# Reordering the last shared-expert blocks around the start of the first routed expert on the tensor and scalar engines

A Trainium2 kernel in raw Bass, reviewed for correctness before it was run.

## The reference

~~~python
import math
import jax, jax.numpy as jnp
from jax import lax
import numpy as np
D_MODEL = 1024
BATCH = 1
SEQ = 512
DEPTH = 1
CHUNK = 64
QBLOCK = 128
A_HEADS = 8
A_HEAD_DIM = 64
A_WIDTH = A_HEADS * A_HEAD_DIM
KV_RANK = 128
IDX_HEADS = 8
IDX_DIM = 64
IDX_TOPK_MAX = 256
IDX_W_SCALE = (IDX_HEADS ** -0.5) * (IDX_DIM ** -0.5)
ATTN_SCALE = A_HEAD_DIM ** -0.5
NUM_BUCKETS = 32
MAX_DISTANCE = 128
B_HEADS = 4
B_KEY_DIM = 128
B_VAL_DIM = 128
B_WIDTH = B_HEADS * B_VAL_DIM
B_FDIM = B_HEADS * B_KEY_DIM
COL_AQ = A_WIDTH
COL_CKV = KV_RANK
COL_IQ = IDX_HEADS * IDX_DIM
COL_IK = IDX_DIM
COL_IW = IDX_HEADS
COL_HQ = B_FDIM
COL_HF = B_FDIM
COL_HI = B_WIDTH
COL_HG = B_WIDTH
IN_WIDTH = COL_AQ + COL_CKV + COL_IQ + COL_IK + COL_IW + COL_HQ + COL_HF + COL_HI + COL_HG
SPLIT_POINTS = (
    COL_AQ,
    COL_AQ + COL_CKV,
    COL_AQ + COL_CKV + COL_IQ,
    COL_AQ + COL_CKV + COL_IQ + COL_IK,
    COL_AQ + COL_CKV + COL_IQ + COL_IK + COL_IW,
    COL_AQ + COL_CKV + COL_IQ + COL_IK + COL_IW + COL_HQ,
    COL_AQ + COL_CKV + COL_IQ + COL_IK + COL_IW + COL_HQ + COL_HF,
    COL_AQ + COL_CKV + COL_IQ + COL_IK + COL_IW + COL_HQ + COL_HF + COL_HI,
)
N_EXPERTS = 64
TOP_K = 8
N_GROUPS = 8
TOPK_GROUPS = 4
EXPERT_DIM = 256
SHARED_DIM = 256
ROUTED_SCALE = 2.5
MOE_BLOCK = 512
DEEPNORM_ALPHA = (2 * DEPTH) ** 0.25
DEEPNORM_BETA = (8 * DEPTH) ** -0.25
kernel_name = "hybrid_dsa_hgrn2_moe_deepnorm_adaln"
def _layernorm(x, g, b, eps=1e-5):
    xf = x.astype(jnp.float32)
    mu = jnp.mean(xf, -1, keepdims=True)
    var = jnp.mean(jnp.square(xf - mu), -1, keepdims=True)
    return ((xf - mu) * lax.rsqrt(var + eps) * g + b).astype(x.dtype)
def _rmsnorm(x, g, eps=1e-6):
    xf = x.astype(jnp.float32)
    return (xf * lax.rsqrt(jnp.mean(xf * xf, -1, keepdims=True) + eps) * g).astype(x.dtype)
def _t5_bucket(rel):
    nb = NUM_BUCKETS // 2
    max_exact = nb // 2
    ret = jnp.where(rel > 0, nb, 0)
    n = jnp.abs(rel)
    nf = jnp.maximum(n, 1).astype(jnp.float32)
    large = max_exact + (jnp.log(nf / max_exact) / math.log(MAX_DISTANCE / max_exact)
                         * (nb - max_exact)).astype(jnp.int32)
    large = jnp.minimum(large, nb - 1)
    return ret + jnp.where(n < max_exact, n, large)
def _dsa_attention(q, c_kv, iq, ik, iw, w_uk, w_uv, rel_bias):
    B, S = q.shape[0], q.shape[1]
    n_blk = S // QBLOCK
    k_sel = min(IDX_TOPK_MAX, S // 4)
    q_lat = jnp.einsum('bshd,hdr->bshr', q, w_uk)
    key_pos = jnp.arange(S, dtype=jnp.int32)
    def blocks(a):
        return a.reshape((B, n_blk, QBLOCK) + a.shape[2:]).swapaxes(0, 1)
    def one_block(args):
        j, qb, iqb, iwb = args
        q_pos = j * QBLOCK + jnp.arange(QBLOCK, dtype=jnp.int32)
        limit = (q_pos // CHUNK + 1) * CHUNK
        rel = jax.nn.relu(jnp.einsum('bthd,bsd->bths', iqb, ik))
        idx_score = jnp.einsum('bth,bths->bts', iwb, rel).astype(jnp.float32)
        admissible = key_pos[None, :] < limit[:, None]
        idx_score = jnp.where(admissible[None], idx_score, -jnp.inf)
        _, sel = lax.top_k(idx_score, k_sel)
        valid = sel < limit[None, :, None]
        c_sel = jax.vmap(lambda cc, ii: cc[ii])(c_kv, sel)
        bias = rel_bias[_t5_bucket(sel - q_pos[None, :, None])]
        logits = (jnp.einsum('bthr,btkr->bthk', qb, c_sel).astype(jnp.float32) * ATTN_SCALE
                  + jnp.transpose(bias, (0, 1, 3, 2)).astype(jnp.float32))
        logits = jnp.where(valid[:, :, None, :], logits, -jnp.inf)
        p = jax.nn.softmax(logits, axis=-1).astype(c_sel.dtype)
        o_lat = jnp.einsum('bthk,btkr->bthr', p, c_sel)
        return jnp.einsum('bthr,hre->bthe', o_lat, w_uv).reshape(B, QBLOCK, A_WIDTH)
    out = lax.map(one_block, (jnp.arange(n_blk, dtype=jnp.int32), blocks(q_lat), blocks(iq), blocks(iw)))
    return out.swapaxes(0, 1).reshape(B, S, A_WIDTH)
def _chunked_gla(q, k, v, logf):
    B, S, H, DK = q.shape
    DV = v.shape[-1]
    n = S // CHUNK
    def to_chunks(a):
        return a.reshape(B, n, CHUNK, H, a.shape[-1]).transpose(1, 0, 3, 2, 4)
    causal = jnp.tril(jnp.ones((CHUNK, CHUNK), dtype=bool))
    def step(state, inp):
        qc, kc, vc, gc = inp
        b = jnp.cumsum(gc, axis=2)
        diff = b[:, :, :, None, :] - b[:, :, None, :, :]
        decay = jnp.exp(jnp.where(causal[:, :, None], diff, -jnp.inf))
        att = jnp.einsum('bhtd,bhsd,bhtsd->bhts', qc, kc, decay)
        o = jnp.einsum('bhts,bhsv->bhtv', att, vc) + jnp.einsum('bhtd,bhdv->bhtv', qc * jnp.exp(b), state)
        b_last = b[:, :, -1:, :]
        state = (jnp.exp(b_last[:, :, 0, :])[..., None] * state
                 + jnp.einsum('bhsd,bhsv->bhdv', kc * jnp.exp(b_last - b), vc))
        return state, o
    state0 = jnp.zeros((B, H, DK, DV), jnp.float32)
    _, o = lax.scan(step, state0, (to_chunks(q), to_chunks(k), to_chunks(v), to_chunks(logf)))
    return o.transpose(1, 0, 3, 2, 4).reshape(B, S, H, DV)
def _hgrn2(hq, hf, hi, hg, lb, gnorm_g):
    B, S = hq.shape[0], hq.shape[1]
    q = jax.nn.silu(hq.astype(jnp.float32)).reshape(B, S, B_HEADS, B_KEY_DIM)
    zf = hf.astype(jnp.float32)
    logf = jnp.logaddexp(jnp.log(lb), jnp.log1p(-lb) + jax.nn.log_sigmoid(zf))
    k = (1.0 - jnp.exp(logf)).reshape(B, S, B_HEADS, B_KEY_DIM)
    logf = logf.reshape(B, S, B_HEADS, B_KEY_DIM)
    v = hi.astype(jnp.float32).reshape(B, S, B_HEADS, B_VAL_DIM)
    o = _chunked_gla(q, k, v, logf)
    o = _rmsnorm(o, gnorm_g) * jax.nn.silu(hg.astype(jnp.float32)).reshape(B, S, B_HEADS, B_VAL_DIM)
    return o.reshape(B, S, B_WIDTH).astype(hq.dtype)
def _moe(u, w_router, router_bias, w_gate, w_up, w_down, ws_gate, ws_up, ws_down):
    B, S, D = u.shape
    T = B * S
    t = u.reshape(T, D)
    scores = jax.nn.sigmoid((t @ w_router).astype(jnp.float32))
    sel_scores = scores + router_bias.astype(jnp.float32)
    grp = sel_scores.reshape(T, N_GROUPS, N_EXPERTS // N_GROUPS)
    grp_score = jnp.sum(lax.top_k(grp, 2)[0], axis=-1)
    _, top_g = lax.top_k(grp_score, TOPK_GROUPS)
    g_mask = jnp.any(top_g[..., None] == jnp.arange(N_GROUPS)[None, None, :], axis=1)
    e_mask = jnp.repeat(g_mask, N_EXPERTS // N_GROUPS, axis=1)
    _, top_e = lax.top_k(jnp.where(e_mask, sel_scores, -jnp.inf), TOP_K)
    w = jnp.take_along_axis(scores, top_e, axis=1)
    w = w / jnp.sum(w, -1, keepdims=True) * ROUTED_SCALE
    gates = jnp.zeros((T, N_EXPERTS), jnp.float32).at[jnp.arange(T)[:, None], top_e].set(w)
    n_blk = -(-T // MOE_BLOCK)
    pad = n_blk * MOE_BLOCK - T
    tp = jnp.pad(t, ((0, pad), (0, 0))).reshape(n_blk, MOE_BLOCK, D)
    gp = jnp.pad(gates, ((0, pad), (0, 0))).reshape(n_blk, MOE_BLOCK, N_EXPERTS).astype(t.dtype)
    def expert_block(args):
        xb, gb = args
        h = jax.nn.silu(jnp.einsum('td,edf->tef', xb, w_gate)) * jnp.einsum('td,edf->tef', xb, w_up)
        return jnp.einsum('tef,efd->td', h * gb[:, :, None], w_down)
    routed = lax.map(expert_block, (tp, gp)).reshape(n_blk * MOE_BLOCK, D)[:T]
    shared = (jax.nn.silu(t @ ws_gate) * (t @ ws_up)) @ ws_down
    return (routed + shared).reshape(B, S, D)
def setup_inputs(seed: int = 0) -> dict:
    key = jax.random.key(seed)
    ks = jax.random.split(key, 26)
    L, D = DEPTH, D_MODEL
    nrm = jax.random.normal
    f32 = jnp.float32
    return {
        "x": nrm(ks[0], (BATCH, SEQ, D), f32),
        "c": nrm(ks[1], (BATCH, D), f32),
        "w_ada": nrm(ks[2], (L, D, 6 * D), f32) * (0.1 * D ** -0.5),
        "b_ada": nrm(ks[3], (L, 6 * D), f32) * 0.02,
        "w_in": nrm(ks[4], (L, D, IN_WIDTH), f32) * D ** -0.5,
        "kv_norm_g": 1.0 + 0.02 * nrm(ks[5], (L, KV_RANK), f32),
        "w_uk": nrm(ks[6], (L, A_HEADS, A_HEAD_DIM, KV_RANK), f32) * KV_RANK ** -0.5,
        "w_uv": nrm(ks[7], (L, A_HEADS, KV_RANK, A_HEAD_DIM), f32) * (DEEPNORM_BETA * KV_RANK ** -0.5),
        "rel_bias": nrm(ks[8], (NUM_BUCKETS, A_HEADS), f32) * 0.5,
        "hgrn_lb": nrm(ks[9], (L, B_FDIM), f32),
        "gnorm_g": 1.0 + 0.02 * nrm(ks[10], (L, B_VAL_DIM), f32),
        "w_out": nrm(ks[11], (L, D, D), f32) * (DEEPNORM_BETA * D ** -0.5),
        "ln1_g": 1.0 + 0.02 * nrm(ks[12], (L, D), f32),
        "ln1_b": 0.02 * nrm(ks[13], (L, D), f32),
        "w_router": nrm(ks[14], (L, D, N_EXPERTS), f32) * D ** -0.5,
        "router_bias": 0.01 * nrm(ks[15], (L, N_EXPERTS), f32),
        "w_gate": nrm(ks[16], (L, N_EXPERTS, D, EXPERT_DIM), f32) * D ** -0.5,
        "w_up": nrm(ks[17], (L, N_EXPERTS, D, EXPERT_DIM), f32) * D ** -0.5,
        "w_down": nrm(ks[18], (L, N_EXPERTS, EXPERT_DIM, D), f32) * (DEEPNORM_BETA * EXPERT_DIM ** -0.5),
        "ws_gate": nrm(ks[19], (L, D, SHARED_DIM), f32) * D ** -0.5,
        "ws_up": nrm(ks[20], (L, D, SHARED_DIM), f32) * D ** -0.5,
        "ws_down": nrm(ks[21], (L, SHARED_DIM, D), f32) * (DEEPNORM_BETA * SHARED_DIM ** -0.5),
        "ln2_g": 1.0 + 0.02 * nrm(ks[22], (L, D), f32),
        "ln2_b": 0.02 * nrm(ks[23], (L, D), f32),
    }
def reference(x, c, w_ada, b_ada, w_in, kv_norm_g, w_uk, w_uv, rel_bias, hgrn_lb, gnorm_g, w_out,
              ln1_g, ln1_b, w_router, router_bias, w_gate, w_up, w_down, ws_gate, ws_up, ws_down,
              ln2_g, ln2_b):
    B, S, D = x.shape
    lbs = jnp.cumsum(jax.nn.softmax(hgrn_lb.astype(jnp.float32), axis=0), axis=0)
    lbs = jnp.clip(lbs - lbs[0:1], 0.0, 1.0 - 1e-6)
    cond = jax.nn.silu(c)
    for l in range(DEPTH):
        mod = cond @ w_ada[l] + b_ada[l]
        sh1, sc1, g1, sh2, sc2, g2 = jnp.split(mod, 6, axis=-1)
        u = x * (1.0 + sc1[:, None]) + sh1[:, None]
        z = u @ w_in[l]
        aq, ckv, iq, ik, iw, hq, hf, hi, hg = jnp.split(z, SPLIT_POINTS, axis=-1)
        ya = _dsa_attention(
            aq.reshape(B, S, A_HEADS, A_HEAD_DIM),
            _rmsnorm(ckv, kv_norm_g[l]),
            iq.reshape(B, S, IDX_HEADS, IDX_DIM),
            ik,
            iw * IDX_W_SCALE,
            w_uk[l], w_uv[l], rel_bias)
        yb = _hgrn2(hq, hf, hi, hg, lbs[l], gnorm_g[l])
        y = jnp.concatenate([ya, yb], axis=-1) @ w_out[l]
        x = _layernorm(DEEPNORM_ALPHA * x + (1.0 + g1[:, None]) * y, ln1_g[l], ln1_b[l])
        u = x * (1.0 + sc2[:, None]) + sh2[:, None]
        y = _moe(u, w_router[l], router_bias[l], w_gate[l], w_up[l], w_down[l],
                 ws_gate[l], ws_up[l], ws_down[l])
        x = _layernorm(DEEPNORM_ALPHA * x + (1.0 + g2[:, None]) * y, ln2_g[l], ln2_b[l])
    return x
_drawn_inputs = setup_inputs
def setup_inputs(seed=0):
    import zlib
    import numpy as np
    out = dict(_drawn_inputs(seed))
    spreads = {}
    factors = {'kv_norm_g': 5.013, 'gnorm_g': 2.901, 'ln2_g': 2.823, 'ln2_b': 2.909}
    for name, (base, spread) in spreads.items():
        noise = np.random.default_rng([zlib.crc32(name.encode()), seed]).standard_normal(out[name].shape)
        drawn = base * np.exp(spread * noise) if base else spread * noise
        out[name] = __import__('jax').numpy.asarray(drawn.astype(out[name].dtype))
    for name, factor in factors.items():
        out[name] = (out[name] * factor).astype(out[name].dtype)
    return out
~~~

## The kernel before

This version passed the check below.

Parts that the change does not touch are left out, as marked.

~~~python
from contextlib import ExitStack
import concourse.bass as bass
import numpy as np
from concourse import mybir
F32 = mybir.dt.float32
BF16 = mybir.dt.bfloat16
F32R = mybir.dt.float32r
I32 = mybir.dt.int32
ALU = mybir.AluOpType
ACT = mybir.ActivationFunctionType
AX_X = mybir.AxisListType.X
P = 128
T, D = 512, 1024
NT = T // P
KD = D // P
HA, DA, R = 8, 64, 128
TOPK = 128
HB, DK = 4, 128
NE, ED, NG, TG, EK = 64, 256, 8, 4, 8
KF = ED // P
ALPHA = 2.0 ** 0.25
ATTN_SCALE = DA ** -0.5
IDX_SCALE = (8 ** -0.5) * (64 ** -0.5)
ROUTED_SCALE = 2.5
NEG = -1.0e30
FILL = -3.0e38
TAKEN = -3.4e38
RING = 4
W = 512
NBIAS = 640
LEVELS = [64, 32, 16, 8, 4, 2, 1]
MAXPASS = NT
UNROLL = 4
J3 = 4
OOB = 4096
# ... lines 36 to 39 left out
def bucket_onehot():
    starts = [8, 12, 16, 23, 32, 46, 64, 91]
    out = np.zeros((32, NBIAS), np.float32)
    for m in range(NBIAS):
        rel = m - (T - 1)
        n = abs(rel)
        b = n if n < 8 else 7 + sum(n >= x for x in starts)
        out[b + (16 if rel > 0 else 0), m] = 1.0
    return out
def one_rows():
# ... lines 50 to 52 left out
def build(nc, x, c, w_ada, b_ada, w_in, kv_norm_g, w_uk, w_uv, rel_bias, hgrn_lb, gnorm_g, w_out,
# ... lines 54 to 64 left out
    mods_d = nc.dram_tensor("mod_rows", (8, W), F32).ap()
    vbias_d = nc.dram_tensor("bias_by_position", (HA, P, NBIAS), F32).ap()
    u2_d = nc.dram_tensor("u2_rows", (T, D), F32).ap()
    y_d = nc.dram_tensor("expert_rows", (T * EK + P, D), F32).ap()
    with ExitStack() as ctx:
        def sb(name, shape, dt=F32, at=ctx):
            return at.enter_context(nc.sbuf_tensor(name, shape, dt))
        def sem(name):
            return ctx.enter_context(nc.semaphore(name))
        ps = [ctx.enter_context(nc.psum_tensor(f"ps{i}", [P, 512], F32)) for i in range(8)]
# ... lines 75 to 140 left out
        PT = big1[:].rearrange("p a (h n) -> p a h n", n=P)
# ... lines 142 to 173 left out
        SHARED = 1
# ... lines 175 to 269 left out
        for n, (kind, parts) in enumerate(units):
            filled[n % RING] += 16 * (1 if kind == "ada" else len(parts))
            full_at.append(filled[n % RING])
        z_tiles = [4, 1 + NT, 4, 4, NT, NT, 4]
# ... lines 274 to 276 left out
        ROWS, ROWS_EARLY = 8, 6
        def unit_full(eng, n):
            eng.wait_ge(ring_full[n % RING], full_at[n])
        def unit_free(eng, n):
            if units[n][0] == "ada":
                eng.wait_ge(ada_used, used_before[n][0])
            else:
                eng.wait_ge(z_done, used_before[n][1])
        block_cols = [0, 128, 384, 768]
        NSTEP = NT * HA + 4
        X_BANK = [0, 4, 5, 6, 1, 2, 3, 4]
        QL_ORDER = [4, 5, 6, 7, 3, 0, 1, 2]
# ... lines 289 to 304 left out
        NB = UNROLL * 6
        ON_DVE = (7, 6, 5)
        DIAGS = 12
# ... lines 308 to 359 left out
        BUF = {(t, k): 6 * t + EK - 1 - k for t in range(NT) for k in range(2, EK)}
        BUF.update({(t, k): 2 * t + 1 - k for t in range(NT) for k in range(2)})
        BEFORE = [(0, 4), (1, 4)]
        AFTER = [(0, 3), (0, 2), (2, 4), (1, 3), (1, 2), (2, 3), (2, 2)]
        AFTER += [(t, k) for t in range(NT - 1) for k in (1, 0)]
        AFTER += [(NT - 1, k) for k in (4, 3, 2, 1, 0)]
        ON_PE = BEFORE + AFTER
        PE_DONE = {c: n + 1 for n, c in enumerate(ON_PE)}
        def pair_loaded(eng, t, k):
            eng.wait_ge(yg_loaded[BUF[t, k] // 2], 32 if k >= 2 else 64)
        def row_at(t, k):
            return yg[:, BUF[t, k], :]
# ... lines 372 to 374 left out
        VIRT = NT
# ... lines 376 to 384 left out
        def steps(eng):
            eng.wait_ge(route_ready, 1)
            more = eng.value_load(nit[0:1, 0:1], min_val=0, max_val=(MAXPASS - 1) * NE)
            return eng.snap(more + NE)
        def sync_tail(sp):
            sp.wait_ge(rows_used, ROWS)
            for dst, src in zip(flat_weights(SHARED), (ws_gate[0], ws_up[0], ws_down[0])):
                j = KD if src.shape[0] == D else KF
                sp.dma_start(dst, src.rearrange("(p j) n -> p (j n)", j=j)).then_inc(shared_loaded, 16)
            def load(s, e, parts=range(3)):
                for k in parts:
                    dst, src = flat_weights(s)[k], (wg_v, wu_v, wd_v)[k]
                    sp.dma_start(dst, src[e] if isinstance(e, int) else src[bass.ds(e, 1)].rearrange("o p n -> (o p) n"))\
                        .then_inc(w_full[s] if k == 2 else gu_full[s], 16)
            for t in range(NT):
                if t == NT - 1:
# ... lines 401 to 448 left out
            for t in range(NT):
                if t < NT - 1:
                    sp.wait_ge(row_out, t + 1)
                else:
                    sp.wait_ge(last_out, 1)
                sp.dma_start(out_t[:, t, :], x1[:, t, :]).then_inc(out_stored, 16)
# ... lines 455 to 490 left out
            tail = pool.snap(pool.to_reg(n_steps - UNROLL), min_val=NE - UNROLL, max_val=MAXPASS * NE)
            expert(tail, 0)
            def rows_of(t, k):
                pool.indirect_dma_start(out=row_at(t, k), out_offset=None, in_=y_d[0:T * EK, :],
                                        in_offset=bass.IndirectOffsetOnAxis(ap=slot8i[:, t * EK + k:t * EK + k + 1], axis=0),
                                        bounds_check=last, oob_is_err=False).then_inc(yg_loaded[BUF[t, k] // 2], 16)
            def pairs(t, *high):
                pool.reg_add(last, zero, T * EK - 1)
                for k in high:
                    rows_of(t, k)
                    rows_of(t, k - 1)
            pool.wait_ge(gu_done, n_steps + (VIRT - 3))
            pool.wait_ge(y_stored, 16 * n_steps - 32)
            pairs(0, 7)
            expert(tail, 1)
            pool.wait_ge(gu_done, n_steps + (VIRT - 2))
            pairs(1, 7)
            pool.wait_ge(y_stored, 16 * n_steps)
            pairs(0, 5)
            pairs(1, 5)
            pool.wait_ge(gu_done, n_steps + (VIRT - 1))
            pairs(2, 5, 7)
            pool.wait_ge(y_stored, 16 * n_steps + 32)
            pool.wait_ge(y2_done, n_steps + (VIRT - 2))
            pairs(0, 3)
            pairs(1, 3)
            pool.wait_ge(y2_done, n_steps + (VIRT - 1))
            pairs(2, 3)
            pool.wait_ge(gu_done, n_steps + VIRT)
            pairs(3, 7, 5)
            pool.wait_ge(y2_done, n_steps + VIRT)
            pairs(3, 3)
            pool.wait_ge(y_stored, 16 * n_steps + 64)
            pool.wait_ge(yg_summed, PE_DONE[0, 2])
            pool.wait_ge(yg_added, 5)
            for t in range(NT):
                pairs(t, 1)
            for b_ in range(2):
                pool.wait_ge(gathered[b_], 8 * n_steps)
        def act_tail(act):
            def weights_high(s):
                act.activation(wd_hi[:], flat_weights(s)[2], ACT.Copy).then_inc(wd_hi_ready, 1)
            def gate_up_high(s, loaded, used):
                act.wait_ge(gu_full[s], loaded)
                if used is not None:
                    act.wait_ge(gu_done, used)
                act.activation(gu_hi[:], gate_up_weights(s)[:, :, 0:J3, :], ACT.Copy).then_inc(gu_hi_ready, 1)
            def rows_high(n):
                act.wait_ge(xt2_done, n + 1)
                act.activation(xT_hi[:], ps[2][:, 0:J3 * P].rearrange("p (j n) -> p j n", n=P), ACT.Copy).then_inc(xt2_act, 1)
            act.wait_ge(rout_done, 1)
            act.activation(rt[:, 0, :], ps[6][:, 0:NT * NE], ACT.Exp, scale=-1.0).then_inc(rout_exp, 1)
            def silu_gate(n, u):
                act.wait_ge(gu_done, n + 1)
                if not isinstance(n, int) or n >= 2:
                    act.wait_ge(ht_done, n - 1)
                act.activation(hs[:, u % 2, :], ps[u % 2][:, 0:ED], ACT.Silu).then_inc(silu_ready, 1)
            def turned(n, u):
                act.wait_ge(ht_done, n + 1)
                if not isinstance(n, int) or n >= 2:
                    act.wait_ge(y2_done, n - 1)
                act.activation(hT_hi[:, u % 2, :, :], ps[4][:, 0:ED].rearrange("p (j n) -> p j n", n=P),
                               ACT.Copy).then_inc(ht_ready, 1)
            def shared_out(t):
                act.wait_ge(y2_done, t + 1)
                act.wait_ge(u2_stored[0], 32)
                act.wait_ge(u2_stored[1], 32)
                act.activation(acc[:, t, 0:512], ps[6][:], ACT.Copy).then_inc(y2_left, 1)
                act.activation(acc[:, t, 512:1024], ps[7][:], ACT.Copy).then_inc(y2_right, 1)
            silu_gate(0, 0)
            silu_gate(1, 1)
            turned(0, 0)
            shared_out(0)
            turned(1, 1)
            shared_out(1)
            act.wait_ge(x1_ready, NT)
            gate_up_high(0, 32, None)
            silu_gate(2, 2)
            silu_gate(3, 3)
            turned(2, 2)
            shared_out(2)
            rows_high(0)
            turned(3, 3)
            shared_out(3)
            n_steps = steps(act)
            def expert(i, u, more=True):
                first = isinstance(i, int)
                if not first or u >= 1:
                    act.wait_ge(y2_done, i + (VIRT + u - 1))
                    act.wait_ge(w_full[(u - 1) % UNROLL], 4 * i + (16 if u >= 1 else 0))
                    weights_high((u - 1) % UNROLL)
                    turned(i + (VIRT + u - 1), u - 1)
                silu_gate(i + (VIRT + u), u)
                if more:
                    rows_high(i + (u + 1))
                    gate_up_high((u + 1) % UNROLL, 8 * i + (32 if u < UNROLL - 1 else 64), i + (VIRT + u + 1))
            for u in range(UNROLL):
                expert(0, u)
            with act.Fori(UNROLL, n_steps - UNROLL, UNROLL) as i:
                for u in range(UNROLL):
                    expert(i, u)
            tail = act.snap(act.to_reg(n_steps - UNROLL), min_val=NE - UNROLL, max_val=MAXPASS * NE)
            for u in range(UNROLL):
                expert(tail, u, u < UNROLL - 1)
            def diagonals(first, end):
                for d in range(first, end):
                    if d >= DIAGS:
                        act.wait_ge(yg_summed, d - DIAGS + 1)
                    t, k = ON_PE[d]
                    g = t * EK + k
                    act.activation(diag[:, d % DIAGS, :], ident[:], ACT.Copy, scale=gate8[:, g:g + 1]).then_inc(diag_ready, 1)
            act.wait_ge(gu_done, n_steps + VIRT)
            diagonals(0, len(BEFORE))
            act.wait_ge(y2_done, n_steps + (VIRT - 1))
            act.wait_ge(w_full[UNROLL - 1], 4 * n_steps)
            weights_high(UNROLL - 1)
            turned(n_steps + (VIRT - 1), UNROLL - 1)
            diagonals(len(BEFORE), len(ON_PE))
            for t in range(NT):
                act.wait_ge(r_ready, NT + t + 1)
                act.activation(stat[:, 16 * t + 15:16 * t + 16], stat[:, 16 * t + 14:16 * t + 15],
                               ACT.Sqrt).then_inc(r_std, 1)
                if t < NT - 1:
                    act.wait_ge(scale_ready, t + 1)
                    act.activation(acc[:, t, :], acc[:, t, :], ACT.Identity, scale=stat[:, 16 * t + 14:16 * t + 15],
                                   bias=stat[:, 16 * t + 13:16 * t + 14]).then_inc(normed, 1)
        def pe_tail(pe, turn_u2, router):
            def gate_up(n, u, s, lhs):
                if not isinstance(n, int) or n >= 2:
                    pe.wait_ge(h_ready, n - 1)
                for k, w in enumerate(slot_weights(s)[0:2]):
                    for j in range(KD):
                        mm = pe.matmul(ps[u % 2][:, k * ED:(k + 1) * ED], lhs(j), w[:, j, :],
                                       start=(j == 0), stop=(j == KD - 1))
                mm.then_inc(gu_done, 1)
            def gate_up_split(n, u):
                pe.wait_ge(h_ready, n - 1)
                pe.wait_ge(gu_full[u], n * 8 + (32 - 8 * (VIRT + u)))
                raw = gate_up_weights(u)
                bank = ps[u % 2][:].rearrange("p (k n) -> p k n", n=ED)
                for j in range(J3, KD):
                    pe.matmul(bank, xT_raw[:, j - J3, :], raw[:, :, j, :], start=(j == J3), stop=False)
                pe.wait_ge(xt2_dve, n - VIRT + 1)
                pe.wait_ge(gu_lo_ready, n - VIRT + 1)
                for j in range(J3):
                    for k, (a, w) in enumerate(((xT_hi, gu_hi), (xT_hi, gu_lo[u]), (xT_lo, gu_hi))):
                        mm = pe.matmul(bank, a[:, j, :], w[:, :, j, :], start=False, stop=(j == J3 - 1 and k == 2))
                mm.then_inc(gu_done, 1)
            def turn_h(n, u):
                pe.wait_ge(h_ready, n + 1)
                if not isinstance(n, int) or n >= 1:
                    pe.wait_ge(ht_lo_ready, n)
                for j in range(KF):
                    mm = pe.transpose(ps[4][:, j * P:(j + 1) * P], hs[:, u % 2, j::KF], ident[:])
                mm.then_inc(ht_done, 1)
            def down(n, u, s, weights):
                pe.wait_ge(ht_lo_ready, n + 1)
                pe.wait_ge(wd_ready, weights)
                if not isinstance(n, int) or n >= 1:
                    pe.wait_ge(y2_left, n)
                    pe.wait_ge(y2_right, n)
                hi, lo = (w[:].rearrange("p (j n) -> p j n", j=KF) for w in (wd_hi, wd_lo[s]))
                passes = [(a, w, j) for j in range(KF) for a, w in ((hT_hi, hi), (hT_hi, lo), (hT_lo, hi))]
                for half in range(2):
                    for k, (a, w, j) in enumerate(passes):
                        mm = pe.matmul(ps[6 + half][:], a[:, u % 2, j, :], w[:, j, half * 512:half * 512 + 512],
                                       start=(k == 0), stop=(k == len(passes) - 1))
                mm.then_inc(y2_done, 1)
            def places():
                pe.wait_ge(mask_ready, 1)
                for t in range(NT):
                    for q in range(t):
                        pe.matmul(ps[2][:, t * NE:(t + 1) * NE], onesb[:], maskb[:, q, :], start=(q == 0), stop=False)
                    pe.matmul(ps[2][:, t * NE:(t + 1) * NE], trib[:], maskb[:, t, :], start=(t == 0), stop=True)
                for t in range(NT):
                    mm = pe.matmul(ps[3][:, 0:NE], onesb[:], maskb[:, t, :], start=(t == 0), stop=(t == NT - 1))
                mm.then_inc(pos_done, 1)
            def tokens_of(n, k):
                pe.wait_ge(hot_ready, n + 1)
                if not isinstance(n, int) or n >= 1:
                    pe.wait_ge(idx_ready, n)
                for t in range(NT):
                    mm = pe.matmul(ps[5][:, 0:2], sel1[:, k % 2, t, :], tok[:, t, :], start=(t == 0), stop=(t == NT - 1))
                mm.then_inc(idx_done, 1)
            def turn_rows(buf):
                for k in range(2):
                    for j in range(4):
                        mm = pe.transpose(ps[2 + k][:, j * P:(j + 1) * P], xg[:, buf, 4 * k + j::KD], ident[:])
                mm.then_inc(xt2_done, 1)
            def shared_gate_up(t, first=0, last=2 * KD):
                if first == 0 and t >= 2:
                    pe.wait_ge(h_ready, t - 1)
                for m in range(first, last):
                    k, j = m // KD, m % KD
                    mm = pe.matmul(ps[t % 2][:, k * ED:(k + 1) * ED], u2T[:, j, t * P:(t + 1) * P],
                                   slot_weights(SHARED)[k][:, j, :], start=(j == 0), stop=(j == KD - 1))
                if last == 2 * KD:
                    mm.then_inc(gu_done, 1)
            pe.wait_ge(shared_loaded, 48)
            turn_u2(NT - 1)
            shared_gate_up(0, 0, 4)
            router(NT - 1)
            shared_gate_up(0, 4)
            shared_gate_up(1)
            turn_h(0, 0)
            pe.wait_ge(rout_exp, 1)
            places()
            down(0, 0, SHARED, 1)
            tokens_of(0, 0)
            turn_h(1, 1)
            tokens_of(1, 1)
            down(1, 1, SHARED, 1)
            shared_gate_up(2)
            shared_gate_up(3)
            turn_h(2, 2)
            down(2, 2, SHARED, 1)
            pe.wait_ge(gathered[0], 16)
            turn_rows(0)
            turn_h(3, 3)
            down(3, 3, SHARED, 1)
            n_steps = steps(pe)
            def expert(i, u, ending=False):
                if not ending or u < UNROLL - 2:
                    tokens_of(i + (u + 2), u)
                pe.wait_ge(xt_raw_ready, i + (u + 1))
                gate_up_split(i + (VIRT + u), u)
                if not ending or u < UNROLL - 1:
                    pe.wait_ge(gathered[(u + 1) % 2], 8 * i + 16 * ((u + 1) // 2 + 1))
                    turn_rows((u + 1) % 2)
                if not isinstance(i, int) or u >= 1:
                    down(i + (VIRT + u - 1), u - 1, (u - 1) % UNROLL, i + (u + 1))
                turn_h(i + (VIRT + u), u)
            for u in range(UNROLL):
                expert(0, u)
            with pe.Fori(UNROLL, n_steps - UNROLL, UNROLL) as i:
                for u in range(UNROLL):
                    expert(i, u)
            tail = pe.snap(pe.to_reg(n_steps - UNROLL), min_val=NE - UNROLL, max_val=MAXPASS * NE)
            for u in range(UNROLL):
                expert(tail, u, True)
            def gated(t, k):
                d = PE_DONE[t, k] - 1
                pe.wait_ge(diag_ready, d + 1)
                pair_loaded(pe, t, k)
                for half in range(2):
                    mm = pe.matmul(ps[2 * t + half][:], diag[:, d % DIAGS, :], row_at(t, k)[:, half * 512:half * 512 + 512],
                                   start=(k == 4), stop=(k == 0))
                mm.then_inc(yg_summed, 1)
            pe.wait_ge(xt2_act, n_steps)
            pe.wait_ge(xt2_dve, n_steps)
            pe.wait_ge(idx_ready, n_steps)
            pe.wait_ge(h_ready, n_steps + VIRT)
            for c in BEFORE:
                gated(*c)
            down(n_steps + (VIRT - 1), UNROLL - 1, UNROLL - 1, n_steps + 1)
            for c in AFTER:
                if c == (NT - 1, 4):
                    pe.wait_ge(y2_left, n_steps + VIRT)
                    pe.wait_ge(y2_right, n_steps + VIRT)
                gated(*c)
        def dve_tail(dve, step):
            sc, sel, gs, m_, tmp, tmp2 = (rt[:, k, :] for k in range(6))
            G = NT * NG
            def seq(ins):
                step(ins)
                step.wait()
            def gate_times_up(n, u):
                dve.wait_ge(silu_ready, n + 1)
                dve.tensor_tensor(hs[:, u % 2, :], hs[:, u % 2, :], ps[u % 2][:, ED:2 * ED], ALU.mult).then_inc(h_ready, 1)
            def weights_low(s, n):
                w = flat_weights(s)[2]
                dve.wait_ge(wd_hi_ready, n)
                dve.tensor_tensor(wd_lo[s][:], w, wd_hi[:].bitcast(F32), ALU.subtract).then_inc(wd_ready, 1)
            def gate_up_low(s, n):
                dve.wait_ge(gu_hi_ready, n + 1)
                dve.tensor_tensor(gu_lo[s][:, :, 0:J3, :], gate_up_weights(s)[:, :, 0:J3, :], gu_hi[:].bitcast(F32),
                                  ALU.subtract).then_inc(gu_lo_ready, 1)
            def rows_low(n):
                dve.wait_ge(xt2_done, n + 1)
                dve.tensor_copy(xT_raw, ps[3][:, 0:(KD - J3) * P].rearrange("p (j n) -> p j n", n=P)).then_inc(xt_raw_ready, 1)
                dve.wait_ge(xt_raw_ready, n + 1)
                dve.wait_ge(xt2_act, n + 1)
                dve.tensor_tensor(xT_lo[:], ps[2][:, 0:J3 * P].rearrange("p (j n) -> p j n", n=P), xT_hi[:].bitcast(F32),
                                  ALU.subtract).then_inc(xt2_dve, 1)
            def turned_low(n, u):
                dve.wait_ge(ht_ready, n + 1)
                dve.tensor_tensor(hT_lo[:, u % 2, :, :], ps[4][:, 0:ED].rearrange("p (j n) -> p j n", n=P),
                                  hT_hi[:, u % 2, :, :].bitcast(F32), ALU.subtract).then_inc(ht_lo_ready, 1)
            weights_low(SHARED, 1)
            dve.wait_ge(rout_exp, 1)
            dve.wait_ge(tri8_ready, 2)
            seq(dve.tensor_scalar(sc, sc, 1.0, None, ALU.add))
            seq(dve.reciprocal(sc, sc))
            seq(dve.tensor_tensor(sel.rearrange("p (t e) -> p t e", e=NE), sc.rearrange("p (t e) -> p t e", e=NE),
                                  rbias[:].unsqueeze(1).broadcast_to([P, NT, NE]), ALU.add))
            for g in range(G):
                step(dve.max(grp[:, 8 * g:8 * g + 8], sel[:, 8 * g:8 * g + 8]))
            step.wait()
            seq(dve.tensor_tensor(gs[:, 0:G], grp[:, 0:8 * G:8], grp[:, 1:8 * G:8], ALU.add))
            gate_times_up(0, 0)
            g4 = gs[:, 0:G].rearrange("p (t g) -> p t g", g=NG)
            other = g4.unsqueeze(2).broadcast_to([P, NT, NG, NG])
            this = g4.unsqueeze(3).broadcast_to([P, NT, NG, NG])
            sq = lambda a: a.rearrange("p (t g h) -> p t g h", g=NG, h=NG)
            step(dve.tensor_tensor(sq(tmp), other, this, ALU.is_gt))
            seq(dve.tensor_tensor(sq(tmp2), other, this, ALU.is_equal))
            seq(dve.tensor_tensor(tmp2.rearrange("p (t n) -> p t n", n=NG * NG), tmp2.rearrange("p (t n) -> p t n", n=NG * NG),
                                  tri8[:].unsqueeze(1).broadcast_to([P, NT, NG * NG]), ALU.mult))
            seq(dve.tensor_tensor(tmp, tmp, tmp2, ALU.add))
            seq(dve.tensor_reduce(gs[:, G:2 * G], tmp.rearrange("p (g h) -> p g h", h=NG), AX_X, ALU.add))
            seq(dve.tensor_scalar(gs[:, 2 * G:3 * G], gs[:, G:2 * G], float(TG), None, ALU.is_lt))
            seq(dve.tensor_scalar(gs[:, 3 * G:4 * G], gs[:, 2 * G:3 * G], -1.0, -FILL, ALU.add, ALU.mult))
# ... lines 803 to 819 left out
            SHIFT = 1.0e6
# ... lines 821 to 907 left out
            def shared_plus_x(t):
                if t == 0:
                    step.wait()
                dve.scalar_tensor_tensor(out=acc[:, t, :], in0=x1[:, t, :], scalar=ALPHA, in1=acc[:, t, :],
                                         op0=ALU.mult, op1=ALU.add).then_inc(sum_ready, 1)
            def expert(i, u, more=True, ending=False):
                if not ending or u < UNROLL - 2:
                    indices(i + (u + 2), u + 2)
                if not ending or u < UNROLL - 3:
                    col = slice(u + 3, u + 4) if isinstance(i, int) else bass.ds(i + (u + 3), 1)
                    one_hots(i + (u + 3), posr[:, :, col], u + 1)
                if not isinstance(i, int) or u >= 1:
                    weights_low((u - 1) % UNROLL, i + (u + 1))
                    turned_low(i + (VIRT + u - 1), u - 1)
                if isinstance(i, int) and u == 0:
                    output_slots((2, 3))
                gate_times_up(i + (VIRT + u), u)
                if more:
                    rows_low(i + (u + 1))
                if isinstance(i, int):
                    shared_gated(u)
                elif ending:
                    shared_plus_x(u)
                if more:
                    gate_up_low((u + 1) % UNROLL, i + (u + 1))
                if not isinstance(i, int) or u >= 1:
# ... lines 934 to 989 left out
        def _(sp):
            def load_unit(n):
# ... lines 992 to 994 left out
                if kind == "ada":
                    slot = ring[:, n % RING, :, :].rearrange("p j n -> p (j n)").rearrange("p (j n) -> p j n", n=D)
                    for k, (col, j0, j1) in enumerate(parts):
                        sp.dma_start(slot[:, j0 % 4:j0 % 4 + j1 - j0, :], ada_v[:, j0:j1, col:col + D])\
                            .then_inc(ada_late if k else ring_full[n % RING], 16)
                    return
                src = {"z": win_v, "out": wout_v}[kind]
# ... lines 1002 to 1065 left out
        NCONST = 8
        @block.scalar
        def _(act):
# ... lines 1069 to 1093 left out
            def evac(dst, func=ACT.Identity, src=None, scale=1.0):
                n = zc[0]
                act.wait_ge(z_done, n + 1)
                act.activation(dst, ps[n % 4][:] if src is None else src(ps[n % 4]), func, scale=scale).then_inc(z_evac, 1)
                zc[0] += 1
            for m in range(4):
# ... lines 1100 to 1130 left out
            def decays(l):
                if l < len(LEVELS):
# ... lines 1133 to 1135 left out
                    act.activation(v[:, :, 1, :], v[:, :, 1, :], ACT.Exp).then_inc(dec_ready, 1)
                elif l == len(LEVELS):
                    act.wait_ge(qk_ready, len(LEVELS))
                    act.activation(dec, b_log, ACT.Exp).then_inc(dec_ready, 1)
                else:
                    act.wait_ge(dif_ready, len(LEVELS) + 1)
                    act.activation(dec, dec, ACT.Exp, scale=-1.0).then_inc(dec_ready, 1)
# ... lines 1143 to 1201 left out
            for s in range(NSTEP):
# ... lines 1203 to 1212 left out
                if 0 <= s - 1 < NT * HA:
                    n = s - 1
                    b, h = n // HA, n % HA
                    act.wait_ge(pt_done, n + 1)
                    if b >= 1 and h % 4 == 0:
                        act.wait_ge(ot_done, 2 * b - 1 + h // 4)
                    act.activation(PT[:, 0:b + 1, h, :],
                                   ps[2 + n % 2][:, 0:P * (b + 1)].rearrange("p (k n) -> p k n", n=P),
                                   ACT.Copy).then_inc(pt_ready, 1)
                if s >= 2 and (s - 2) % 4 == 3 and s - 2 < NT * HA:
                    g = (s - 2) // 4
                    act.wait_ge(ot_done, g + 1)
                    if g >= 2:
                        act.wait_ge(y_done, g - 1)
                    act.activation(oT[:, g % 2, :], ps[4 + g % 2][:], ACT.Copy).then_inc(ot_ready, 1)
                if s >= 4 and (s - 4) % 8 == 7 and s - 4 < NT * HA:
                    b = (s - 4) // 8
                    act.wait_ge(yat_done, b + 1)
# ... lines 1231 to 1242 left out
            act.wait_ge(u2_ready, NT)
            act.activation(wd_hi[:], flat_weights(SHARED)[2], ACT.Copy).then_inc(wd_hi_ready, 1)
            act_tail(act)
        @block.tensor
        def _(pe):
# ... lines 1248 to 1271 left out
            def feature_tile(unit, col):
                bank = z_bank()
                for j in range(KD):
                    if unit == Z0 and col == 0:
                        pe.wait_ge(ut_ready, j + 1)
                    mm = pe.matmul(bank[:], ring[:, unit % RING, j, col:col + P], uT[:, j, :],
# ... lines 1278 to 1319 left out
            def level(L):
                if L == 0:
# ... lines 1322 to 1326 left out
                    k_, q_ = kT, qT
                else:
                    pe.wait_ge(qk_ready, L)
                    k_, q_ = ke, qe
# ... lines 1331 to 1338 left out
            for n in range(12):
# ... lines 1340 to 1342 left out
                if n < 8:
                    token_tile(unit, m, 0, W)
                else:
                    feature_tile(unit, m * P)
                if n == 2:
# ... lines 1348 to 1361 left out
            def to_features(c_):
                pe.wait_ge(o_norm, c_ + 1)
                if c_ < 2:
                    pe.wait_ge(ket_ready, c_ + 1)
                else:
                    pe.wait_ge(ybt_ready, c_ - 1)
                for h in range(HB):
                    mm = pe.transpose(ps[c_ % 2][:, h * P:(h + 1) * P], adaacc[:, 1, h * P:(h + 1) * P], ident[:])
                mm.then_inc(ybt_done, 1)
            def latent_query(i):
                if i >= 2:
                    pe.wait_ge(ql_ready, i - 1)
                else:
                    pe.wait_ge(ket_ready, NT - 1)
                h = QL_ORDER[i]
# ... lines 1377 to 1408 left out
            for s in range(NSTEP):
# ... lines 1410 to 1417 left out
                if 0 <= s - 1 < NT * HA:
# ... lines 1419 to 1424 left out
                    mm.then_inc(pt_done, 1)
                if s >= 2 and (s - 2) % 4 == 3 and s - 2 < NT * HA:
                    g = (s - 2) // 4
                    pe.wait_ge(pt_ready, s - 1)
# ... lines 1429 to 1434 left out
                    mm.then_inc(ot_done, 1)
                if s >= 3 and (s - 3) % 4 == 3 and s - 3 < NT * HA:
                    g = (s - 3) // 4
                    pe.wait_ge(ot_ready, g + 1)
                    if g % 2 == 0 and g >= 2:
                        pe.wait_ge(y_ready, g // 2)
                    for k in range(4):
# ... lines 1442 to 1444 left out
                    mm.then_inc(y_done, 1)
                if s >= 4 and (s - 4) % 8 == 7 and s - 4 < NT * HA:
                    b = (s - 4) // 8
                    pe.wait_ge(y_ready, b + 1)
# ... lines 1449 to 1453 left out
            def project(t):
                if t >= 2:
                    pe.wait_ge(r_read, t - 1)
                for half in range(2):
                    for j in range(KD):
                        src = yaT if j < 4 else ybT
                        mm = pe.matmul(ps[2 * (t % 2) + half][:], src[:, j % 4, t * P:(t + 1) * P],
                                       ring[:, (OUT0 + half) % RING, j, :], start=(j == 0), stop=(j == KD - 1))
# ... lines 1462 to 1496 left out
        def _(dve):
            step = Steps(dve, v_seq)
            def ada_terms(w, j0, dst, used, late=False):
                for j in range(j0, j0 + 4):
                    if j == 0:
                        ins = dve.tensor_scalar(dst, w[:, 0, :], ccol[:, 1, 0:1], None, ALU.mult)
                    else:
                        step.wait()
                        ins = dve.scalar_tensor_tensor(out=dst, in0=w[:, j % 4, :], scalar=ccol[:, 1, j:j + 1], in1=dst,
                                                       op0=ALU.mult, op1=ALU.add)
                    if j == j0 + 3:
                        ins.then_inc(used, 1)
                    else:
                        step(ins)
                    if j == 5 and late:
                        dve.wait_ge(ada_late, 16)
            def ada_rows(k):
# ... lines 1514 to 1517 left out
            def last_row(i):
# ... lines 1519 to 1524 left out
                if j == 0:
                    ins = dve.tensor_scalar(dst, w, ccol[:, 1, 0:1], None, ALU.mult)
                else:
                    step.wait()
                    ins = dve.scalar_tensor_tensor(out=dst, in0=w, scalar=ccol[:, 1, j:j + 1], in1=dst, op0=ALU.mult, op1=ALU.add)
                if i % KD == KD - 1:
                    ins.then_inc(rows_used, 1)
                else:
                    step(ins)
                if i == KD - 1:
# ... lines 1535 to 1556 left out
            for b in (3, 2, 1):
                w = P * (b + 1)
                sc = scores[:, b, 0:w]
                for h in range(8):
                    dve.wait_ge(rel_relu, n + 1)
                    if h == 0:
                        dve.tensor_scalar(sc, work[:, n % 2, 0:w], iw[:, b, 0:1], None, ALU.mult).then_inc(rel_used, 1)
                    else:
                        dve.wait_ge(rel_used, n)
                        dve.scalar_tensor_tensor(out=sc, in0=work[:, n % 2, 0:w], scalar=iw[:, b, h:h + 1], in1=sc,
# ... lines 1567 to 1606 left out
            def merge(L):
                li = len(LEVELS) if L == 0 else L - 1
                for h in range(HB):
                    dve.wait_ge(att_done, 4 * L + h + 1)
# ... lines 1611 to 1613 left out
            for l, m in enumerate(LEVELS):
# ... lines 1615 to 1620 left out
                if l == 0:
                    merge(0)
                else:
                    merge(l)
                dve.wait_ge(dec_ready, l + 1)
# ... lines 1626 to 1646 left out
            def carry(c_):
                dve.wait_ge(kv_done, c_ + 1)
                dve.wait_ge(o_done, c_ + 1)
                for h in range(HB):
                    hc = slice(h * P, (h + 1) * P)
                    if c_ == 0:
                        ins = dve.tensor_copy(state[:, hc], ps[6 + c_ % 2][:, hc])
                    else:
                        ins = dve.scalar_tensor_tensor(out=state[:, hc], in0=state[:, hc],
                                                       scalar=small[:, 160 + h * NT + c_:161 + h * NT + c_],
                                                       in1=ps[6 + c_ % 2][:, hc], op0=ALU.mult, op1=ALU.add)
                    if h < HB - 1:
                        step(ins)
                    else:
                        ins.then_inc(state_ready, 1)
            for c_ in range(NT):
# ... lines 1663 to 1682 left out
            for s in range(NSTEP):
                if s < NT * HA:
# ... lines 1685 to 1691 left out
                    if s % 2 == 1:
                        last_row(s // 2)
                if s >= 3 and (s - 3) % 8 == 7 and s - 3 < NT * HA:
                    b = (s - 3) // 8
                    dve.wait_ge(lg_exp, 8 * (b + 1))
# ... lines 1697 to 1713 left out
            for t in range(NT):
                dve.wait_ge(wo_done, t + 1)
                for half in range(2):
                    hs_ = slice(half * W, half * W + W)
                    ins = dve.tensor_tensor(r1[:, t % 2, hs_], ps[2 * (t % 2) + half][:], mods[:, 0, hs_], ALU.mult)
                    if half == 0:
                        step(ins)
                    else:
                        ins.then_inc(r_read, 1)
                if t == 1:
# ... lines 1724 to 1741 left out
def kernel(**inputs):
# ... lines 1743 to 1750 left out
    for name in names:
        a = _np.ascontiguousarray(inputs[name])
        arrays[f"in_{name}"] = a
        args.append(nc.dram_tensor(f"in_{name}", a.shape, mybir.dt.from_np(a.dtype), kind="ExternalInput").ap())
    out = nc.dram_tensor("out_0", (1, T, D), F32, kind="ExternalOutput").ap()
# ... lines 1756 to 1760 left out
~~~

## The change

The down projections of the last two shared-expert token blocks, and the copies of their results out of PSUM, move later. The transposes and splits that feed the first routed experts can then start sooner. On PE, `down(2, 2, SHARED, 1)` follows `turn_h(3, 3)`, and block 3's `down` goes into the first routed step, in the place where later steps finish their predecessor's `down`. ACT follows the same order: `shared_out(2)` comes after `turned(3, 3)`, and `shared_out(3)` runs in the first step after `rows_high(1)`.

~~~diff
--- before.py
+++ after.py
@@ -567,12 +567,11 @@
             gate_up_high(0, 32, None)
             silu_gate(2, 2)
             silu_gate(3, 3)
             turned(2, 2)
-            shared_out(2)
             rows_high(0)
             turned(3, 3)
-            shared_out(3)
+            shared_out(2)
             n_steps = steps(act)
             def expert(i, u, more=True):
                 first = isinstance(i, int)
                 if not first or u >= 1:
@@ -580,9 +579,12 @@
                     act.wait_ge(w_full[(u - 1) % UNROLL], 4 * i + (16 if u >= 1 else 0))
                     weights_high((u - 1) % UNROLL)
                     turned(i + (VIRT + u - 1), u - 1)
                 silu_gate(i + (VIRT + u), u)
-                if more:
+                if first and u == 0:
+                    rows_high(1)
+                    shared_out(3)
+                elif more:
                     rows_high(i + (u + 1))
                     gate_up_high((u + 1) % UNROLL, 8 * i + (32 if u < UNROLL - 1 else 64), i + (VIRT + u + 1))
             for u in range(UNROLL):
                 expert(0, u)
@@ -702,13 +704,12 @@
             down(1, 1, SHARED, 1)
             shared_gate_up(2)
             shared_gate_up(3)
             turn_h(2, 2)
-            down(2, 2, SHARED, 1)
             pe.wait_ge(gathered[0], 16)
             turn_rows(0)
             turn_h(3, 3)
-            down(3, 3, SHARED, 1)
+            down(2, 2, SHARED, 1)
             n_steps = steps(pe)
             def expert(i, u, ending=False):
                 if not ending or u < UNROLL - 2:
                     tokens_of(i + (u + 2), u)
@@ -718,8 +719,10 @@
                     pe.wait_ge(gathered[(u + 1) % 2], 8 * i + 16 * ((u + 1) // 2 + 1))
                     turn_rows((u + 1) % 2)
                 if not isinstance(i, int) or u >= 1:
                     down(i + (VIRT + u - 1), u - 1, (u - 1) % UNROLL, i + (u + 1))
+                else:
+                    down(VIRT - 1, 3, SHARED, 1)
                 turn_h(i + (VIRT + u), u)
             for u in range(UNROLL):
                 expert(0, u)
             with pe.Fori(UNROLL, n_steps - UNROLL, UNROLL) as i:
~~~

## The check

The check is the build for the chip, then a run in the instruction-level simulator with its race detector on. The run must end, and the outputs must be finite and agree with the reference within bounds. The ways it can end:

A. it passes
B. a data race: two accesses to the same memory (SBUF, PSUM or DRAM) that nothing orders, a PSUM bank conflict among them
C. a semaphore race: a wait that different increments can meet, or an increment or clear that is not ordered with a wait and can change what the wait sees
D. deadlock or hang: instructions wait on each other for ever, whether the build finds the cycle, the simulator stops, or the run times out
E. NaN or inf turns up in an output or on the way
F. wrong values: finite, but they differ from the reference by more than the check allows
G. a read of memory that was never written or still holds another tile's data, or an access out of bounds
H. the build refuses the kernel: no space, an operand or instruction that the hardware rules do not allow, or a check of the builder such as low-precision accumulation
I. the chip stops the program with an error

## The review, before the run

Steps 0–3 are the shared blocks and routed step r is n = 4 + r. The risks are the PSUM hand-offs of `ps[6]`/`ps[7]`, `ps[4]` and `ps[2]`/`ps[3]`, the `hT_hi`, `wd_hi` and `gu_hi` buffers, and the counting semaphores.

**Moved work, found safe**
- `ps[6]`/`ps[7]`: `down(3, 3, SHARED, 1)` waits for `y2_left` and `y2_right` >= 3, which ACT supplies in `shared_out(2)`. That copy sits before `steps(act)` and needs only `y2_done` >= 3, from `down(2)`. No cycle arises here.
- `down(4)` needs `y2_left` >= 4. `shared_out(3)` supplies it, and it precedes ACT's work of `expert(0, 1)`.
- `ps[4]`: `turn_h(3)` still waits for `ht_lo_ready` >= 3 and `turn_h(4)` for >= 4, so both readers are finished.
- `hT_hi`: block 2 uses buffer 0 and block 3 uses buffer 1. `turned(4, 0)` reuses buffer 0 behind `y2_done` >= 3.
- `wd_hi`: `weights_high(0)` in `expert(0, 1)` waits for `y2_done` >= 4, so the moved `down(3)` has finished with the shared copy.
- `ps[2]`/`ps[3]`: `turn_rows(1)` follows `gate_up_split(4)`, whose waits for `xt_raw_ready` >= 1 and `xt2_dve` >= 1 mean the previous rows were read.
- `xT_hi`: `rows_high(1)` follows `silu_gate(4)`, which waits for `gu_done` >= 5.
- The PE `else` branch runs only for integer i with u == 0, so exactly once.

**ACT's new branch in the first step, least trusted**

The old body under `if more:` held two calls, `rows_high(i + (u + 1))` and `gate_up_high((u + 1) % UNROLL, ...)`. The new `if first and u == 0:` branch calls `rows_high(1)` and `shared_out(3)` only. Both old calls now sit under `elif more:`, so `gate_up_high(1, 32, 5)` is never issued. `act_tail` is shown in full, and no other call replaces it.

`gu_hi_ready` is incremented only by `gate_up_high`. `gate_up_high(0, 32, None)` brings it to 1. The next increment should come in `expert(0, 0)` but is now in `expert(0, 1)`, after `silu_gate(5, 1)`. Following each engine:

- DVE in `expert(0, 0)` still calls `gate_up_low(1, 1)`, which waits for `gu_hi_ready` >= 2. The count is 1, so `gu_lo_ready` stays at 1.
- PE in `expert(0, 1)` gets past `tokens_of(3, 1)` and `xt_raw_ready` >= 2. It issues the raw matmuls of `gate_up_split(5, 1)`, then stops at `pe.wait_ge(gu_lo_ready, n - VIRT + 1)`, which asks for 2. `gu_done` stays at 5.
- ACT finishes `shared_out(3)`, `weights_high(0)` and `turned(4, 0)`, then enters `silu_gate(5, 1)`, whose `act.wait_ge(gu_done, n + 1)` asks for 6.

So ACT waits for PE, PE for DVE, and DVE for ACT. The only increment that could release DVE lies behind ACT's wait. The Trainium skill's "Debugging Trainium Hangs" lists an unsatisfiable set of semaphore waits as a cause of kernel-level hangs.

Without the cycle, every later `gu_hi_ready` wait would still be one short, and slot 1's low half would be formed against another expert's high half. The hang comes first, so no wrong output is produced.

**Could something fail earlier?** The moved accesses keep their guards up to the stall, and no new shape, dtype or operand appears that a build would refuse. Some DVE lines around the shared blocks are not shown. Their known handshakes (`ht_ready`, `xt2_act`, `silu_ready`) are still met under the new order.

Chances: A 2%, B 2%, C 1%, D 92%, E 0.5%, F 1%, G 0.5%, H 0.5%, I 0.5%.

Forecast: D.

## The result

The version deadlocked.

~~~text
DeadlockException: Deadlock detected!
simulate(): machine quiescent with 48 timeline(s) still parked — deadlock:
  core 0 I-1193: parked on SemWait { wait: SyncWait { sync_type: semaphore, id: 196, ant_name: Some("gu_done"), wait_mode: sem_ge_imm, wait_value: Some(6), wait_reg: None }, receive_overhead_ns: 4 }
  core 0 I-176: parked on SemWait { wait: SyncWait { sync_type: semaphore, id: 204, ant_name: Some("y2_done"), wait_mode: sem_ge_reg, wait_value: None, wait_reg: Some("SP_tmp_162") }, receive_overhead_ns: 0 }
  core 0 I-2852: parked on DeviceAcquire { device: Engine { engine: PE, component: WAIT_STAGE }, role: OTHER, parts: DeviceParts { mask: 65535, mode: 0 } }
  core 0 I-2852: parked on SemWait { wait: SyncWait { sync_type: semaphore, id: 229, ant_name: Some("gu_lo_ready"), wait_mode: sem_ge_imm, wait_value: Some(2), wait_reg: None }, receive_overhead_ns: 29 }
  core 0 I-2853: parked on DeviceAcquire { device: Engine { engine: PE, component: WAIT_STAGE }, role: OTHER, parts: DeviceParts { mask: 65535, mode: 0 } }
  core 0 I-2854: parked on DeviceAcquire { device: Engine { engine: PE, component: WAIT_STAGE }, role: OTHER, parts: DeviceParts { mask: 65535, mode: 0 } }
  core 0 I-2855: parked on DeviceAcquire { device: Engine { engine: PE, component: WAIT_STAGE }, role: OTHER, parts: DeviceParts { mask: 65535, mode: 0 } }
  core 0 I-2856: parked on DeviceAcquire { device: Engine { engine: PE, component: WAIT_STAGE }, role: OTHER, parts: DeviceParts { mask: 65535, mode: 0 } }
  core 0 I-2857: parked on DeviceAcquire { device: Engine { engine: PE, component: WAIT_STAGE }, role: OTHER, parts: DeviceParts { mask: 65535, mode: 0 } }
  core 0 I-2858: parked on DeviceAcquire { device: Engine { engine: PE, component: WAIT_STAGE }, role: OTHER, parts: DeviceParts { mask: 65535, mode: 0 } }
  core 0 I-2859: parked on DeviceAcquire { device: Engine { engine: PE, component: WAIT_STAGE }, role: OTHER, parts: DeviceParts { mask: 65535, mode: 0 } }
  core 0 I-2867: parked on DeviceAcquire { device: Engine { engine: PE, component: WAIT_STA
~~~

## The repair

A later version passed the same check. Against the failing version:

~~~diff
--- before.py
+++ after.py
@@ -574,23 +574,22 @@
             n_steps = steps(act)
             def expert(i, u, more=True):
                 first = isinstance(i, int)
                 if not first or u >= 1:
                     act.wait_ge(y2_done, i + (VIRT + u - 1))
                     act.wait_ge(w_full[(u - 1) % UNROLL], 4 * i + (16 if u >= 1 else 0))
                     weights_high((u - 1) % UNROLL)
                     turned(i + (VIRT + u - 1), u - 1)
                 silu_gate(i + (VIRT + u), u)
-                if first and u == 0:
-                    rows_high(1)
-                    shared_out(3)
-                elif more:
+                if more:
                     rows_high(i + (u + 1))
+                    if first and u == 0:
+                        shared_out(3)
                     gate_up_high((u + 1) % UNROLL, 8 * i + (32 if u < UNROLL - 1 else 64), i + (VIRT + u + 1))
             for u in range(UNROLL):
                 expert(0, u)
             with act.Fori(UNROLL, n_steps - UNROLL, UNROLL) as i:
                 for u in range(UNROLL):
                     expert(i, u)
             tail = act.snap(act.to_reg(n_steps - UNROLL), min_val=NE - UNROLL, max_val=MAXPASS * NE)
             for u in range(UNROLL):
                 expert(tail, u, u < UNROLL - 1)
~~~

## Why

The fault is on ACT, in `expert` of `act_tail`. Before the change, `if more:` held two calls: `rows_high(i + (u + 1))` and `gate_up_high((u + 1) % UNROLL, ...)`. The new `if first and u == 0:` branch holds `rows_high(1)` and `shared_out(3)`, and the old pair moved under `elif more:`. In the first step, i = 0 and u = 0, the call that evaluates to `gate_up_high(1, 32, 5)` is therefore never issued.

That call makes the high half of expert 1's gate and up weights and raises `gu_hi_ready`. No other function in `act_tail` raises this semaphore. It stands at 1, from `gate_up_high(0, 32, None)`.

In code order:

- **ACT.** After the first step comes `expert(0, 1)`: `weights_high(0)`, `turned(4, 0)`, then `silu_gate(5, 1)`, which waits for `gu_done` >= 6. The next `gate_up_high`, for slot 2, stands after that wait.
- **DVE.** In `expert(0, 0)` it does `gate_times_up(4, 0)`, `rows_low(1)` and `shared_gated(0)`, then `gate_up_low(1, 1)`, which waits for `gu_hi_ready` >= 2. Its subtraction would raise `gu_lo_ready` to 2.
- **PE.** `gate_up_split(4, 0)` passes with `gu_lo_ready` at 1 and brings `gu_done` to 5 (four shared blocks plus one expert). In `expert(0, 1)`, `gate_up_split(5, 1)` issues its raw matmuls and meets `pe.wait_ge(gu_lo_ready, n - VIRT + 1)`, that is 5 - 4 + 1 = 2. Its increment of `gu_done` to 6 comes after that wait.

PE waits for DVE, DVE for ACT, and ACT for PE. The message shows `gu_lo_ready` at wait value 2 on I-2852, an instruction that is also listed as parked on acquiring PE's `WAIT_STAGE`. It shows `gu_done` at wait value 6 as well, which fits `silu_gate(5, 1)`. The wait on `y2_done` whose register is `SP_tmp_162` fits a consumer of a later `down` that never comes.

The repair restores `if more:` around both old calls and nests only the extra work in it: `if first and u == 0:` followed by `shared_out(3)`. The first step then runs `rows_high(1)`, `shared_out(3)` and `gate_up_high(1, 32, 5)`. The last call waits for `gu_done` >= 5, which PE has already raised in `gate_up_split(4, 0)`. It brings `gu_hi_ready` to 2, so DVE, PE and ACT go on in turn.

Placing `shared_out(3)` before `gate_up_high` adds no cycle. It waits for `y2_done` >= 4, and PE's `down(VIRT - 1, 3, SHARED, 1)` stands before the wait for `gu_lo_ready` >= 2.

This is a cure: it puts back the missing producer and its data and, apart from that call's own waits, alters no wait. The one hunk in ACT's `expert` is the whole repair. The PE reordering and the move of `shared_out(2)` were left alone. They have no part in the fault, since the later version passed with them.

Not settled: the printed output is cut off, so DVE's wait on `gu_hi_ready` is read from the code, and the `gu_done` line does not name its engine. Placing `gate_up_high` before `shared_out(3)` was not run.

## On a chip

The kernel should hang on a chip too, because the call that raises `gu_hi_ready` to 2 lies behind a wait that this very increment must release; no timing can break that. This rests on the code and on the Trainium skill's "Debugging Trainium Hangs", which gives unsatisfiable semaphore waits as a cause of kernel-level hangs; a chip run is not run.

## The review in hindsight

The review was right in letter and cause. The deciding step was to compare the old body of `if more:` with the new branch call by call: "The new `if first and u == 0:` branch calls `rows_high(1)` and `shared_out(3)` only."

It then looked for any other increment of `gu_hi_ready`, found none before the next step, and followed each engine to its wait. The values it reached, `gu_lo_ready` >= 2 on PE and `gu_done` >= 6 for `silu_gate(5, 1)`, both stand as wait values in the tool's message.

It also cleared the moved `down` and `shared_out` calls one by one. The repaired version, which keeps those moves and passes, bears that out. The run shows no real flaw in the review. Two details are loose without harm: the wait for `xt_raw_ready` stands in PE's `expert`, not in `gate_up_split`, and `shared_out` also waits for `u2_stored`, which `shared_out(0)` has already seen met.

## What to carry to other kernels

When a branch that special-cases the first trip is put in front of an existing body, list every call of the old body and check that the new branch still makes each one. A dropped call can be a semaphore's only increment for that trip. Count that semaphore against its waiters on the other engines, then see whether the next increment stands behind a wait that those engines can release only after their own blocked wait: if so, the missing call is a deadlock; if not, every later wait on that count is still one short, so the last one can still hang, and the data that the call should have made is still missing. Extra work for one trip is less likely to drop a call when it is nested inside the old body than when it is put in an alternative to it; its place among the waits still has to be checked.
